# A change to a kernel

A Trainium2 kernel in Tile for eight cores. Each change is traced through the code before it is run; then its result is given, and at the end why.

## The inputs

From the reference program:

~~~python
D_MODEL = 1024
BATCH = 1
SEQ = 512
DEPTH = 1
PLE_DIM = 256
CONV_CH = 512
CONV_WIDTH = 31
ATTN_HEADS = 4
ATTN_HD = 64
ATTN_VD = 2 * ATTN_HD
ATTN_QK = ATTN_HEADS * 2 * ATTN_HD
ATTN_W = ATTN_HEADS * ATTN_VD
POOL_CH = 512
POOL_WINDOWS = (2, 4, 8, 16)
POOL_GROUPS = 4
POOL_GC = POOL_CH // POOL_GROUPS
N_BRANCH = 3
D_FF = 4 * D_MODEL
REL_BUCKETS = 32
REL_MAX_DIST = 128
Q_BLOCK = 128
EPS = 1e-6
IN_SPLITS = (CONV_CH, CONV_CH, ATTN_QK, ATTN_QK, ATTN_W, POOL_CH, N_BRANCH * D_MODEL)
D_IN = CONV_CH * 2 + ATTN_QK * 2 + ATTN_W + POOL_CH + N_BRANCH * D_MODEL
kernel_name = "hybrid_gated_conv_diffattn_pool_block"
_drawn_inputs = setup_float32
def setup_float32(seed: int = 0) -> dict:
    key = jax.random.key(0)
    ks = jax.random.split(key, 32)
    f32 = jnp.float32
    def nrm(k, shape, fan_in):
        return jax.random.normal(k, shape, f32) * (fan_in ** -0.5)
    def gain(k, shape):
        return 1.0 + 0.05 * jax.random.normal(k, shape, f32)
    def small(k, shape):
        return 0.02 * jax.random.normal(k, shape, f32)
    L = DEPTH
    return {
        "x": jax.random.normal(ks[0], (BATCH, SEQ, D_MODEL), f32),
        "p": jax.random.normal(ks[1], (DEPTH, BATCH, SEQ, PLE_DIM), f32),
        "rel_bias": 0.5 * jax.random.normal(ks[2], (REL_BUCKETS, ATTN_HEADS), f32),
        "g_pre_mix": gain(ks[3], (L, D_MODEL)),
        "w_in": nrm(ks[4], (L, D_MODEL, D_IN), D_MODEL),
        "conv_dw_w": nrm(ks[5], (L, CONV_WIDTH, 1, CONV_CH), CONV_WIDTH),
        "conv_dw_b": small(ks[6], (L, CONV_CH)),
        "conv_ln_g": gain(ks[7], (L, CONV_CH)),
        "conv_ln_b": small(ks[8], (L, CONV_CH)),
        "w_conv_out": nrm(ks[9], (L, CONV_CH, D_MODEL), CONV_CH),
        "lam_p": 0.1 * jax.random.normal(ks[10], (L, 4, ATTN_HD), f32),
        "subln_g": gain(ks[11], (L, ATTN_VD)),
        "w_attn_out": nrm(ks[12], (L, ATTN_W, D_MODEL), ATTN_W),
        "pool_w": nrm(ks[13], (L, POOL_GROUPS, POOL_GC, POOL_GC), POOL_GC),
        "pool_scale": gain(ks[14], (L, POOL_CH)),
        "w_pool_out": nrm(ks[15], (L, POOL_CH, D_MODEL), POOL_CH),
        "w_out": nrm(ks[16], (L, D_MODEL, D_MODEL), D_MODEL),
        "g_post_mix": gain(ks[17], (L, D_MODEL)),
        "g_pre_mlp": gain(ks[18], (L, D_MODEL)),
        "w_mlp_in": nrm(ks[19], (L, D_MODEL, D_FF), D_MODEL),
        "w_mlp_out": nrm(ks[20], (L, D_FF, D_MODEL), D_FF),
        "g_post_mlp": gain(ks[21], (L, D_MODEL)),
        "w_ple_proj": nrm(ks[22], (L, PLE_DIM, D_MODEL), PLE_DIM),
        "w_ple_gate": nrm(ks[23], (L, D_MODEL, D_MODEL), D_MODEL),
    }
def setup_float32(seed=0):
    import zlib
    import numpy as np
    out = dict(_drawn_inputs(seed))
    spreads = {}
    factors = {'conv_dw_b': 3.995, 'conv_ln_g': 2.897, 'conv_ln_b': 8.0}
    for name, (base, spread) in spreads.items():
        noise = np.random.default_rng([zlib.crc32(name.encode()), seed]).standard_normal(out[name].shape)
        drawn = base * np.exp(spread * noise) if base else spread * noise
        out[name] = __import__('jax').numpy.asarray(drawn.astype(out[name].dtype))
    for name, factor in factors.items():
        out[name] = (out[name] * factor).astype(out[name].dtype)
    return out
def setup_inputs():
    return {k: jnp.asarray(v).astype(jnp.bfloat16) for k, v in setup_float32(0).items()}
~~~

## The kernel

This version passes the check below. Parts that the changes do not touch are left out, as marked.

~~~python
import ml_dtypes
import numpy as np
import concourse.tile as tile
from concourse import bass, mybir
from concourse.libnrt import PhysicalAddress, get_dma_mask_from_physical
from concourse.replica_groups import logical_to_physical_core_id
BF = mybir.dt.bfloat16
F = mybir.dt.float32
A = mybir.AluOpType
AF = mybir.ActivationFunctionType
AX = mybir.AxisListType
S = 512
D = 1024
EPS = 1e-6
ALL = ("core_a", "core_b", "hbm")
OFF_CA, OFF_CB, OFF_Q, OFF_K, OFF_V, OFF_PU, OFF_GL = 0, 512, 1024, 1536, 2048, 2560, 3072
def input_shard_spec():
    return {
        "x": (None, ALL, None),
        "p": (None, None, ALL, None),
        "rel_bias": (None, ("core_a", "core_b")),
        "pool_scale": (None, ("core_a", "core_b")),
        "conv_dw_w": (None, None, None, ALL),
        "conv_dw_b": (None, ALL),
        "w_mlp_in": (None, None, ALL),
        "w_mlp_out": (None, ALL, None),
    }
def _bucket(n):
    if n < 16:
        return n
    v = np.float32(np.log(np.float32(n) / np.float32(16))) / np.float32(np.log(128 / 16)) * np.float32(16)
    return min(16 + int(v), 31)
# ... lines 33 to 52 left out
    bands = np.zeros((8, 128, 272), np.float32)
    for core in range(8):
# ... lines 55 to 66 left out
def kernel(tc, ins, outs):
    nc = tc.nc
    V, SC, PE, GP, SY = nc.vector, nc.scalar, nc.tensor, nc.gpsimd, nc.sync
# ... lines 70 to 73 left out
    c_dr = nc.inline_tensor(c_np, name="cstb")
    bands_dr = nc.inline_tensor(bands_np, name="bands")
    hank = nc.dram_tensor("hankel", [1, 384], BF, kind="Internal")
    sync_dep = mybir.DependencyInfo(mybir.DependencyClass.Sync, mybir.DependencyReason.DATA)
    with tc.sbuf_pool(name="sb", bufs=1) as sb, tc.psum_pool(name="ps", bufs=8) as ps:
        def bank(nm, dt=F):
            return ps.tile([128, 512 if dt == F else 1024], dt, name=nm, tag="bk")
        def T(nm, shape, dt=BF, **kw):
            return sb.tile(shape, dt, name=nm, **kw)
        def tmp(nm):
            return sb.tile([128, 512], F, name=nm, tag="tmp", bufs=3)
        h_src = [T(f"hs{i}", [128, 128]) for i in range(4)]
        h_all = [T(f"ha{i}", [128, 8, 128]) for i in range(4)]
        g_src, g_all = [T(f"gs{i}", [128, 8, 64]) for i in range(3)], T("g_all", [128, 8, 192])
        u_src, u_all = T("u_src", [128, 8, 64]), T("u_all", [128, 8, 64])
        p_src, p_all = T("p_src", [128, 8, 64]), T("p_all", [128, 8, 64])
        o_src, o_all = T("o_src", [128, 8, 64]), T("o_all", [128, 8, 64])
        x1_src = [T(f"x1s{i}", [128, 128]) for i in range(4)]
        x1_all = [T(f"x1a{i}", [128, 8, 128]) for i in range(4)]
        f_src = [T(f"fs{i}", [128, 8, 128 if i < 3 else 64]) for i in range(5)]
        f_all = [T(f"fa{i}", [128, 8, 128 if i < 3 else 64]) for i in range(5)]
        y_src = [T(f"ys{i}", [128, 256]) for i in range(2)]
        y_all = [T(f"ya{i}", [128, 8, 256]) for i in range(2)]
        recv = [*h_all, g_all, u_all, p_all, o_all, *x1_all, *f_all, *y_all]
        with tc.collective(replica_groups=groups, shared_outs=[r[:] for r in recv], sems=len(recv) + 3) as cc, tc.manual_schedule():
            sems = list(cc.sems)
            def a2a(dst, src):
                sem = sems.pop()
                inc = cc.remote_dma_broadcast_einops(dst[:], src, remote_sem=sem, rearrange="R p S f -> S p R f")
                cc.wait_inc(sem, inc, acquire=[dst[:]])
            def gather(dst, src):
                sem = sems.pop()
                inc = cc.remote_dma_broadcast_einops(dst[:], src, remote_sem=sem, repeat="R p f -> S p R f")
                cc.wait_inc(sem, inc, acquire=[dst[:]])
            def memset(nm, shape, v, dt=BF):
                t = T(nm, shape, dt)
                V.memset(t[:], v)
                return t
            b3 = lambda ap, k: ap.rearrange("p (k t) -> p k t", k=k)
            bc = lambda ap, k: ap.unsqueeze(1).to_broadcast([128, k, 64])
            bt = lambda ap, k: ap.unsqueeze(2).to_broadcast([128, k, 64])
            xo, gpre, csa, oh = T("xo", [128, 512]), T("gpre", [128, 512]), T("csa", [128, 320]), T("oh", [33, 384])
            SY.dma_start(out=xo[:], in_=ins["x"][0].rearrange("t (h c) -> (t h) c", h=2))
            SC.preload_act_table_set("natural_log_exp_and_others")
            SC.dma_start(out=csa[:], in_=a_dr[:, 0:320])
            SC.dma_start(out=gpre[:], in_=bass.AP(ins["g_pre_mix"], 0, [[0, 64], [512, 2], [1, 512]]))
            pid = SY.partition_id()
            ident, e2, e2h = csa[:, 0:128], csa[:, 128:256], csa[:, 256:320]
            eh = memset("eh", [128, 2], -0.5, F)
            eps1 = memset("eps1", [128, 1], EPS, F)
            SC.dma_start(out=oh[:], in_=a_dr[0:33, 320:704])
            up = memset("up", [128, 544], 0.0)
            rel = memset("rel", [33, 1], 1.0)
            taps = memset("taps", [16, 128], 0.0)
            rows = memset("rows", [64, 128], 0.0)
            GP.dma_start(out=rel[0:32, :], in_=ins["rel_bias"][:, :])
            GP.dma_start(out=taps[0:16, 0:64], in_=ins["conv_dw_w"][0, 0:31:2, 0, :])
            GP.dma_start(out=taps[0:15, 64:128], in_=ins["conv_dw_w"][0, 1:31:2, 0, :])
            w_in = ins["w_in"][0].rearrange("(k p) f -> p k f", p=128)
            w_in6 = w_in[:, :, 0:3072].rearrange("p k (c f) -> p k c f", c=6)
            wqk, wc = T("wqk", [128, 8, 2, 64]), T("wc", [128, 8, 2, 64])
            wvp, wgl = T("wvp", [128, 8, 192]), T("wgl", [128, 8, 384])
            cst, bands, hsb = T("cst", [128, 384]), T("bands_sb", [128, 272]), T("hsb", [128, 256])
            anti, e_even, e_odd = cst[:, 0:128], cst[:, 128:256], cst[:, 256:384]
            for i in range(2):
                SY.dma_start(out=wqk[:, :, i, :], in_=w_in6[:, :, 2 + i, bass.ds(pid * 64, 64)])
            for i in range(2):
                SY.dma_start(out=wc[:, :, i, :], in_=w_in6[:, :, i, bass.ds(pid * 64, 64)])
            warm = bank("warm")
            def heat(n):
                for _ in range(n):
                    PE.matmul(warm[:], lhsT=up[:, 0:128], rhs=up[:, 0:512], start=True, stop=True)
            heat(5)
            npow = [0]
            def power(o, i, n, scale=None, after=None):
                npow[0] += 1
                rows_ = o.shape[0]
                v = T(f"pw{npow[0]}", [128, n], F)
                if scale is None:
                    V.tensor_scalar(v[0:rows_, :], i, EPS, None, op0=A.add)
                else:
                    V.tensor_scalar(v[0:rows_, :], i, scale, EPS, op0=A.mult, op1=A.add)
                GP.tensor_tensor(o, v[0:rows_, :], eh[0:rows_, 0:n], op=A.pow)
                if after is not None:
                    V.tensor_scalar(o, o, after, None, op0=A.mult)
            xsq, msh = T("xsq", [128, 512]), T("msh", [128, 1], F)
            SC.activation(xsq[:], xo[:], AF.Square, scale=1.0 / 32, accum_out=msh[:])
            pairf = T("pairf", [128, 128], F)
            V.tensor_copy(pairf[:], e2)
            ms_ps = bank("ms_ps")
            PE.matmul(ms_ps[:, 0:1], lhsT=pairf[:], rhs=msh[:], start=True, stop=True)
            rsx = T("rsx", [128, 1], F)
            SC.activation(rsx[:], ms_ps[:, 0:1], AF.Ln, bias=eps1[:])
            SC.activation(rsx[:], rsx[:], AF.Exp, scale=-0.5)
            xg = T("xg", [128, 512])
            V.tensor_tensor(xg[:], xo[:], gpre[:], op=A.mult)
            dgx = T("dgx", [128, 128])
            V.tensor_scalar(dgx[:], ident, rsx[:], None, op0=A.mult)
            heat(1)
            b_ps = bank("b_ps")
            PE.matmul(b_ps[0:1, 0:384], lhsT=rel[:], rhs=oh[:], start=True, stop=True)
            b_row = T("b_row", [1, 384])
            SC.copy(b_row[:], b_ps[0:1, 0:384])
            SC.dma_start(out=hank[:, :], in_=b_row[:])
            ht_ps = bank("ht_ps")
            for c in range(4):
                PE.matmul(ht_ps[:, c * 128:(c + 1) * 128], lhsT=xg[:, c * 128:(c + 1) * 128], rhs=dgx[:], start=True, stop=True)
            for c in range(4):
                src = ht_ps[:, c * 128:(c + 1) * 128].rearrange("p (t h) -> p h t", h=2)
                dst = h_src[c][:].rearrange("p (h t) -> p h t", h=2)
                if c % 2:
                    SC.copy(dst, src)
                else:
                    hs_ins = V.tensor_copy(dst, src)
            SC.preload_act_table_set("exp_and_others")
            for c in range(4):
                gather(h_all[c], h_src[c][:])
            h_of = lambda k: h_all[k % 4][:, :, (k // 4) * 64:(k // 4) * 64 + 64]
            korder = (0, 4, 1, 5, 2, 6, 3, 7)
            ld = SY.dma_start(out=cst[:], in_=c_dr[:, :])
            tc.add_manual_dep(ld.ins, hs_ins.ins.name, sync_dep, reason="exchanges first")
            SY.dma_start(out=hsb[:], in_=bass.AP(hank, 0, [[1, 128], [1, 256]]))
            SY.dma_start(out=wvp[:, :, 128:192], in_=w_in6[:, :, 5, bass.ds(pid * 64, 64)])
            w_last = SY.dma_start(out=wvp[:, :, 0:128], in_=w_in[:, :, bass.ds((pid // 2) * 128 + OFF_V, 128)])
            pw = T("pw", [64, 128])
            SY.dma_start(out=pw[:], in_=ins["pool_w"][0].rearrange("g c d -> (g c) d")[bass.ds(pid * 64, 64), :])
            SY.dma_start(out=bands[:], in_=bands_dr[bass.ds(pid, 1), :, :].rearrange("a p f -> (a p) f"))
            spot, r0 = {}, 0
            for nm in ("conv_dw_b", "conv_ln_g", "conv_ln_b", "pool_scale", "subln_g", "g_post_mix", "g_pre_mlp", "g_post_mlp"):
                if nm == "conv_dw_b":
                    n = 1
                    GP.dma_start(out=rows[0:1, 0:64], in_=ins[nm][0:1, :])
                else:
                    n = ins[nm].shape[1] // 128
                    GP.dma_start(out=rows[r0:r0 + n, :], in_=ins[nm][0].rearrange("(k p) -> k p", p=128))
                spot[nm] = (r0, r0 + n)
                r0 += n
            lamp = T("lamp", [128, 4, 64])
            GP.dma_start(out=lamp[:].rearrange("p a b -> p (a b)"),
                         in_=ins["lam_p"][0].rearrange("a b -> (a b)").unsqueeze(0).partition_broadcast(128).rearrange("p a f -> p (a f)"))
            p_own = T("p_own", [64, 256])
            for t in y_all:
                GP.memset(t[:], 0.0)
            flight = [w_last]
            def held(ins_, n=3):
                if len(flight) >= n:
                    tc.add_manual_dep(ins_.ins, flight[-n].ins.name, sync_dep, reason="keep the DMA queue short")
                flight.append(ins_)
            def load_w(nm, src, kt, n, step, depth=3):
                w = T(nm, [128, kt, n])
                v = src.rearrange("(k p) f -> p k f", p=128)
                for i in range(0, kt, step):
                    held(SY.dma_start(out=w[:, i:i + step, :], in_=v[:, i:i + step, :]), depth)
                return w
            v_gl = w_in[:, :, bass.ds(pid * 384 + OFF_GL, 384)]
            for i in range(0, 8, 2):
                held(SY.dma_start(out=wgl[:, i:i + 2, :], in_=v_gl[:, i:i + 2, :]), 4)
            wpo = load_w("wpo", ins["w_pool_out"][0], 4, D, 1, 4)
            wco = load_w("wco", ins["w_conv_out"][0], 4, D, 1, 4)
# ... lines 233 to 236 left out
            def load_wo(pieces, after=None, n=3):
                for kk, c in pieces:
                    ld = SY.dma_start(out=wo[:, kk:kk + 4, c:c + 256], in_=wo_v[:, kk:kk + 4, c:c + 256])
                    if after is not None:
                        tc.add_manual_dep(ld.ins, after.ins.name, sync_dep, reason="exchanges first")
                    after = None
                    held(ld, n)
# ... lines 244 to 246 left out
            def load_gate(r, n=3):
                for k in r:
                    held(SY.dma_start(out=wpg[:, k, :], in_=wpg_v[:, k, :]), n)
            def load_rest(after):
                w2_v = ins["w_mlp_out"][0].rearrange("(k p) f -> p k f", p=128)
                for k in (4, 6):
                    ld = SY.dma_start(out=w1[:, k:k + 2, :], in_=w1_v[:, k:k + 2, :])
                    if k == 4:
                        tc.add_manual_dep(ld.ins, after.ins.name, sync_dep, reason="exchanges first")
                    held(ld)
                for k in range(4):
                    held(SY.dma_start(out=w2[:, k, :], in_=w2_v[:, k, :]))
                load_gate(range(1, 8))
            qT, kT = memset("qT", [128, S], 0.0), memset("kT", [128, S], 0.0)
            neg512, ones1 = memset("neg512", [128, 128], -1.0 / 512), memset("ones1", [128, 128], 1.0)
            c512, c128 = memset("c512", [128, 1], 1.0 / 512), memset("c128", [128, 1], 1.0 / 128)
# ... lines 263 to 268 left out
            V.tensor_copy(wt[:], tp_ps[:, 0:16])
            dg = T("dg", [128, 16, 64])
            V.tensor_tensor(dg[:], e2h.unsqueeze(1).to_broadcast([128, 16, 64]),
                            wt[:].unsqueeze(2).to_broadcast([128, 16, 64]), op=A.mult)
            xT_ps = bank("xT_ps", BF)
            for c in range(4):
                PE.transpose(xT_ps[:, c * 128:(c + 1) * 128], xo[:, c * 128:(c + 1) * 128], ident)
            xT = T("xT", [128, 512])
            V.tensor_copy(xT[:].rearrange("p (h c t) -> p c h t", h=2, c=4), xT_ps[:, 0:512].rearrange("p (c t h) -> p c h t", h=2, c=4))
            heat(1)
            def block(t, w, m0, m1, r):
                for i in r:
                    PE.matmul(t[:], lhsT=w[:, korder[i], m0:m1], rhs=h_of(korder[i]), start=i == 0, stop=i == 7)
            wqk_f, wc_f = wqk[:].rearrange("p k c f -> p k (c f)"), wc[:].rearrange("p k c f -> p k (c f)")
            qk, cab = bank("qk"), bank("cab")
            for w, t, r in ((wqk_f, qk, (0, 2)), (wc_f, cab, (0, 2)), (wqk_f, qk, (2, 8))):
                block(t, w, 0, 128, range(*r))
            SC.activation(qT[0:64, :], qk[0:64, :], AF.Copy, scale=0.125)
            V.tensor_copy(kT[0:64, :], qk[64:128, :])
            block(cab, wc_f, 0, 128, range(2, 8))
            nm, pr, sm, rc, dgi, s_ps = {}, {}, {}, {}, {}, {}
            def scores(i):
                n = (i + 1) * 128
                s_ps[i] = s = bank("s_ps")
                PE.matmul(s[:, 0:n], lhsT=qT[:, i * 128:(i + 1) * 128], rhs=kT[:, 0:n], start=True, stop=False)
                if i:
                    PE.matmul(s[:, n - 256:n], lhsT=anti, rhs=hsb[:], start=False, stop=True)
                else:
                    PE.matmul(s[:, 0:128], lhsT=anti, rhs=hsb[:, 128:256], start=False, stop=True)
            def rowmax(i):
                n = (i + 1) * 128
                nm[i] = T(f"nm{i}", [128, 1], F)
                V.tensor_reduce(nm[i][:], s_ps[i][:, 0:n], axis=AX.X, op=A.max, negate=True)
            def expo(i):
                n = (i + 1) * 128
                pr[i], sm[i] = T(f"pr{i}", [128, n]), T(f"sm{i}", [128, 1], F)
                SC.activation(pr[i][:], s_ps[i][:, 0:n], AF.Exp, bias=nm[i][:], accum_out=sm[i][:])
            def recip(i):
                rc[i], dgi[i] = T(f"rc{i}", [128, 1], F), T(f"dg{i}", [128, 128])
                V.reciprocal(rc[i][:], sm[i][:])
                V.tensor_scalar(dgi[i][:], ident, rc[i][:], None, op0=A.mult)
            for i in (3, 2, 1, 0):
                scores(i)
            cth = T("cth", [64, S])
            SC.activation(cth[:], cab[64:128, :], AF.Tanh, scale=0.5)
            rowmax(3)
            expo(3)
            V.scalar_tensor_tensor(up[0:64, 30:542], cth[:], 1.0, cab[0:64, :], op0=A.add, op1=A.mult)
            V.tensor_copy(up[64:128, 29:541], up[0:64, 30:542])
            for i in (2, 1, 0):
                rowmax(i)
                expo(i)
                recip(i + 1)
            vp = T("vp", [128, 4, 192])
            vps = {}
            def vp_mm(t):
                vps[t] = bank("vp_ps")
                for i, k in enumerate(korder):
                    for hh in range(2):
                        PE.matmul(vps[t][hh * 64:hh * 64 + 64, 0:192], lhsT=h_of(k)[:, 2 * t + hh, :], rhs=wvp[:, k, :], start=i == 0, stop=i == 7)
            vp_mm(0)
            rt_ps = bank("rt_ps", BF)
            PE.transpose(rt_ps[:, 0:64], rows[:], ident[0:64, 0:64])
            vp_mm(1)
            recip(0)
            cols = T("cols", [128, 64], F)
            V.tensor_copy(cols[:], rt_ps[:, 0:64])
            V.tensor_copy(vp[:, 0, :], vps[0][:, 0:192])
            V.tensor_copy(vp[:, 1, :], vps[1][:, 0:192])
            col = lambda nm: cols[:, spot[nm][0]:spot[nm][1]]
            cv = bank("cv")
            for j in range(16):
                h2 = (j % 2) * 64
                PE.matmul(cv[h2:h2 + 64, :], lhsT=dg[:, j, :], rhs=up[:, 2 * j:2 * j + 512], start=j < 2, stop=j >= 14)
            SC.activation(u_src[:].rearrange("p s t -> p (s t)"), cv[:], AF.Identity, bias=col("conv_dw_b"))
            a2a(u_all, u_src[:])
            lngh, g08 = T("lngh", [128, 8], F), T("g08", [128, 1], F)
            V.tensor_scalar(lngh[:], cols[:, spot["conv_ln_g"][0]:spot["conv_ln_b"][1]], 0.5, None, op0=A.mult)
            V.tensor_scalar(g08[:], col("subln_g"), 0.8, None, op0=A.mult)
            lprod, lsum = T("lprod", [128, 2, 64], F), T("lsum", [128, 2], F)
            V.tensor_tensor(lprod[:], lamp[:, 0:4:2, :], lamp[:, 1:4:2, :], op=A.mult)
            V.reduce_sum(lsum[:], lprod[:], axis=AX.X)
            lexp, nlam = T("lexp", [128, 2], F), T("nlam", [128, 1], F)
            SC.activation(lexp[:], lsum[:], AF.Exp)
            V.tensor_scalar(nlam[:], lexp[:, 1:2], lexp[:, 0:1], -0.2, op0=A.subtract, op1=A.add)
            pts, pt = {}, {}
            def p_mm(i):
                pts[i] = bank("pt_ps")
                for j in range(i + 1):
                    PE.matmul(pts[i][:, j * 128:(j + 1) * 128], lhsT=pr[i][:, j * 128:(j + 1) * 128], rhs=dgi[i][:], start=True, stop=True)
            def p_ev(i):
                n = (i + 1) * 128
                pt[i] = T(f"pt{i}", [128, n])
                if i % 2:
                    SC.copy(pt[i][:], pts[i][:, 0:n])
                else:
                    V.tensor_copy(pt[i][:], pts[i][:, 0:n])
            o_ps = bank("o_ps")
            def pv(i):
                for j in range(i + 1):
                    PE.matmul(o_ps[:, i * 128:(i + 1) * 128], lhsT=vp[:, j, 0:128], rhs=pt[i][:, j * 128:(j + 1) * 128], start=j == 0, stop=j == i)
            p_mm(3)
            p_ev(3)
            vp_mm(2)
            V.tensor_copy(vp[:, 2, :], vps[2][:, 0:192])
            p_mm(2)
            p_ev(2)
            vp_mm(3)
            V.tensor_copy(vp[:, 3, :], vps[3][:, 0:192])
            p_mm(1)
            p_ev(1)
            p_mm(0)
            p_ev(0)
            pv(2)
            pv(1)
            pv(0)
            pv(3)
            usum = T("usum", [128, 64])
            with nc.allow_low_precision("mean operand"):
                V.tensor_reduce(usum[:], u_all[:].rearrange("p r t -> p t r"), axis=AX.X, op=A.add)
            V.tensor_copy(o_src[:].rearrange("p s t -> p (s t)"), o_ps[:])
            a2a(o_all, o_src[:])
            pp = bank("pp")
            for j in range(4):
                bd = bands[:, 0:128] if j else bands[:, 144:272]
                PE.matmul(pp[0:64, j * 128:(j + 1) * 128], lhsT=vp[:, j, 128:192], rhs=bd, start=True, stop=j == 0)
                if j:
                    PE.matmul(pp[0:64, j * 128:j * 128 + 16], lhsT=vp[:, j - 1, 128:192], rhs=bands[:, 128:144], start=False, stop=True)
            p_mix = T("p_mix", [64, 512])
            SC.copy(p_mix[:], pp[0:64, :])
            def bcast(nm, r, by=None):
                d = T(nm + "_d", [64, 64])
                V.tensor_scalar(d[:], ident[0:64, 0:64], r, None, op0=A.mult)
                t = bank(nm)
                PE.matmul(t[:, 0:64], lhsT=by[:] if by is not None else ones1[0:64, :], rhs=d[:], start=True, stop=True)
                return t[:, 0:64]
            gl = {}
            def gate_mm(i, r):
                if i not in gl:
                    gl[i] = bank("gl")
                block(gl[i], wgl, i * 128, (i + 1) * 128, r)
            def gate_act(i):
                act = SC.activation(g_src[i][:], gl[i][:].rearrange("p (s t) -> p s t", s=8), AF.Tanh, scale=0.5)
                sem, dst = sems.pop(), g_all[:, :, i * 64:(i + 1) * 64]
                inc = cc.remote_dma_broadcast_einops(dst, g_src[i][:], remote_sem=sem, rearrange="R p S f -> S p R f")
                cc.wait_inc(sem, inc, acquire=[dst])
                return act
            gate_mm(0, range(4))
            p2 = bank("p2")
            PE.matmul(p2[:], lhsT=pw[:], rhs=p_mix[:], start=True, stop=True)
            SC.activation(p_src[:].rearrange("p s t -> p (s t)"), p2[:], AF.Copy, scale=col("pool_scale"))
            a2a(p_all, p_src[:])
            xc = bank("xc")
            for i in range(4):
                o = xc[:, i * 64:(i + 1) * 64]
                PE.matmul(o, lhsT=e_even, rhs=u_all[:, 2 * i, :], start=True, stop=False)
                PE.matmul(o, lhsT=e_odd, rhs=u_all[:, 2 * i + 1, :], start=False, stop=False)
                PE.matmul(o, lhsT=neg512[:], rhs=usum[:], start=False, stop=True)
            sqc, xcs = T("sqc", [128, 256]), T("xcs", [128, 256], F)
# ... lines 428 to 473 left out
            def project(t, w, act, kt, r=range(8), d0=0):
                for d in r:
                    for k in range(kt):
                        PE.matmul(t[:, (d - d0) * 64:(d - d0 + 1) * 64], lhsT=w[:, k, d * 128:(d + 1) * 128], rhs=act[:, k * 64:(k + 1) * 64], start=k == 0, stop=k == kt - 1)
# ... lines 478 to 495 left out
            def gated(i, m, o, t):
                V.tensor_tensor(m[:, hf[i]], gates[:, o + i * 256:o + 256 + i * 256], t, op=A.mult)
            def plus(i, o, a, b):
                V.tensor_tensor(o[:, hf[i]], a[:, hf[i]], b[:, hf[i]], op=A.add)
# ... lines 500 to 511 left out
            def mo_stat(q):
                for k in (2 * q, 2 * q + 1):
                    PE.matmul(ss[:, 0:64], lhsT=c1024b[:], rhs=msq[:, k * 64:(k + 1) * 64], start=k == 0, stop=k == 7)
            def mo_mm(q, ks):
                for k in ks:
                    for d in (2 * q, 2 * q + 1):
                        PE.matmul(mo[q][:, (d % 2) * 64:(d % 2) * 64 + 64], lhsT=wo[:, k, d * 128:(d + 1) * 128], rhs=mg[:, k * 64:(k + 1) * 64], start=k == 0 and d % 2 == 0, stop=k == 7 and d % 2 == 1)
            def w1_gain(r):
                for k in r:
                    V.tensor_scalar(w1[:, k, :], w1[:, k, :], col("g_pre_mlp")[:, k:k + 1], None, op0=A.mult)
# ... lines 522 to 546 left out
            for k in range(2):
                for hh in range(2):
                    PE.matmul(pj[hh * 64:hh * 64 + 64, :], lhsT=pT[:, k * 64:(k + 1) * 64], rhs=wpp[:, k, hh * 512:(hh + 1) * 512], start=k == 0, stop=k == 1)
            for i in range(4):
                sl = slice(i * 128, (i + 1) * 128)
                V.tensor_tensor(b3(t1[:, sl], 2), b3(mgp[:, sl], 2), bc(r1b[:], 2), op=A.mult)
                x1_ins = V.tensor_tensor(x1_src[i][:], t1[:, sl], xT[:, sl], op=A.add)
                gather(x1_all[i], x1_src[i][:])
            load_rest(x1_ins)
            w1_gain(range(2, 4))
            SC.activation(pjs[:], pj[:], AF.Copy, scale=0.5)
            x1g = tmp("x1g")
            def x1_gate(r):
                for k in r:
                    for hh in range(2):
                        PE.matmul(x1g_ps[hh * 64:hh * 64 + 64, :], lhsT=blk(x1_src, k), rhs=wpg[:, k, hh * 512:(hh + 1) * 512], start=k == 0, stop=k == 7)
            x1g_ps = bank("x1g_ps")
            x1_gate(range(1))
            x1t_ps, s2 = bank("x1t_ps", BF), bank("s2")
            def x1_tr(r):
                for k in r:
                    hh = (k // 4) * 64
                    PE.transpose(x1t_ps[hh:hh + 64, (k % 4) * 128:(k % 4 + 1) * 128], blk(x1_src, k), ident)
            x1_tr(range(4))
            for i in range(4):
                SC.activation(x1sq[:, i * 128:(i + 1) * 128], x1_src[i][:], AF.Square)
            xs2 = xcs
            GP.tensor_tensor(xs2[:], x1sq[:, 0:256], x1sq[:, 256:512], op=A.add)
            for n in (128, 64):
                GP.tensor_tensor(xs2[:, 0:n], xs2[:, 0:n], xs2[:, n:2 * n], op=A.add)
            SC.preload_act_table_set("exp_and_others")
            a_sb = T("a_sb", [128, 4, 512])
            hid = [bank(f"hid{b}") for b in range(4)]
            def h_mm(b, k):
                rhs = x1_all[k // 2][:, :, (k % 2) * 64:(k % 2) * 64 + 64]
                PE.matmul(hid[b][:], lhsT=w1[:, k, b * 128:(b + 1) * 128], rhs=rhs, start=k == 0, stop=k == 7)
            for k in range(4):
                for b in range(4):
                    h_mm(b, k)
                if k == 1:
                    x1_tr(range(4, 8))
            V.tensor_tensor(c1[:], x1t_ps[:, 0:512], pjs[:], op=A.add)
            w1_gain(range(4, 8))
            for b in range(4):
                for k in range(4, 8):
                    h_mm(b, k)
                rl = sb.tile([128, 512], BF, name="rl", bufs=2)
                SC.activation(rl[:], hid[b][:], AF.Relu)
                V.tensor_tensor(a_sb[:, b, :], rl[:], rl[:], op=A.mult)
            for hh in (0, 64):
                PE.matmul(s2[hh:hh + 64, 0:1], lhsT=xs2[:, 0:64], rhs=c1024f[:], start=True, stop=True)
            v2, e3 = T("v2", [128, 1], F), T("e3", [128, 1], F)
            V.tensor_scalar(v2[:], s2[:, 0:1], EPS, None, op0=A.add)
            V.scalar_tensor_tensor(e3[:], v2[:], EPS, v2[:], op0=A.mult, op1=A.mult)
            fsq, fg = T("fsq", [128, 512]), T("fg", [128, 512])
            fsum = {}
# ... lines 603 to 621 left out
            def f_red(i):
                n = 64 * len(pieces[i])
                if i < 4:
                    t = T("fsum", [128, 128], F, bufs=2)
                    V.tensor_reduce(t[:, 0:n], f_all[i][:].rearrange("p r f -> p f r"), axis=AX.X, op=A.add)
                else:
                    t = bank("fsum")
                    for r in range(8):
                        PE.matmul(t[:, 0:n], lhsT=ident, rhs=f_all[i][:, r, :], start=r == 0, stop=r == 7)
                fst[i] = t
            def f_post(i):
                n, o, t = 64 * len(pieces[i]), pieces[i][0] * 64, fst[i]
                SC.activation(fsq[:, o:o + n], t[:, 0:n], AF.Square)
                V.tensor_tensor(b3(fg[:, o:o + n], n // 64), b3(t[:, 0:n], n // 64), bt(col("g_post_mlp")[:, pieces[i][0]:pieces[i][-1] + 1], n // 64), op=A.mult)
            def f_stat(i):
                for k in pieces[i]:
                    for hh in (0, 64):
                        PE.matmul(s3[hh:hh + 64, 0:1], lhsT=fsq[:, k * 64:(k + 1) * 64], rhs=c1024[:], start=k == 0, stop=k == 7)
            def f_gate(i, halves=(0, 1)):
                for q in halves:
                    for k in pieces[i]:
                        for hh in range(2):
                            c = hh * 512 + q * 256
                            PE.matmul(fgg[q][hh * 64:hh * 64 + 64, 0:256], lhsT=fg[:, k * 64:(k + 1) * 64], rhs=wpg[:, k, c:c + 256], start=k == 0, stop=k == 7)
            def f_tr(i):
                for k in pieces[i]:
                    hh = (k // 4) * 64
                    PE.transpose(fgt[hh:hh + 64, (k % 4) * 128:(k % 4 + 1) * 128], fg[:, k * 64:(k + 1) * 64], ident)
            def f_use(i):
                f_stat(i)
                f_gate(i)
                f_tr(i)
# ... lines 654 to 679 left out
            v3, r3 = T("v3", [128, 1], F), T("r3", [128, 1], F)
            V.tensor_scalar(v3[:], s3[:, 0:1], e3[:], None, op0=A.add)
            GP.tensor_tensor(r3[:], v3[:], eh[:, 0:1], op=A.pow)
            f_tr(4)
            x1_gate(range(4, 8))
            for q in range(2):
                SC.copy(x1g[:, q * 256:(q + 1) * 256], x1g_ps[:, q * 256:(q + 1) * 256])
                for i in (3, 4):
                    f_gate(i, (q,))
            pre, gt, pr2, x2 = tmp("pre"), T("gt", [128, 512]), T("pr2y", [128, 512]), T("x2", [128, 512])
            fs_ = m3
            hv = [slice(0, 256), slice(256, 512)]
            for i, sl in enumerate(hv):
                SC.activation(fs_[:, sl], fgt[:, sl], AF.Copy, scale=r3[:])
                GP.tensor_tensor(x2[:, sl], fs_[:, sl], c1[:, sl], op=A.add)
                V.scalar_tensor_tensor(pre[:, sl], fgg[i][:, 0:256], r3[:], x1g[:, sl], op0=A.mult, op1=A.add)
            ov = out[0].rearrange("(r t) (h n) -> h t r n", t=64, h=2)
            for i, sl in enumerate(hv):
                SC.activation(gt[:, sl], pre[:, sl], AF.Tanh, scale=0.5)
                V.tensor_tensor(pr2[:, sl], gt[:, sl], pjs[:, sl], op=A.mult)
                V.tensor_tensor(y_src[i][:], pr2[:, sl], x2[:, sl], op=A.add)
            y_sems = [sems.pop() for _ in range(2)]
            for arm in tc.SwitchCoreId([mybir.EngineType.Pool], n=256):
                me = arm.logical % 8
                core = [PhysicalAddress.from_phys(logical_to_physical_core_id(arm.logical - me + r, arm.node_id_4), node_id=arm.node_id_4) for r in range(8)]
                masks = [get_dma_mask_from_physical(c.phys, core[0].phys) for c in core]
                for i in range(2):
                    if me:
                        cc.remote_dma(y_all[i][:, me, :], y_src[i][:], remote_sem=y_sems[i], pid=core[0].pnc, routing_id=core[0].rid, dma_engine_mask=masks[me])
                    else:
                        cc.wait_inc(y_sems[i], sum(bin(m).count("1") for m in masks[1:]), acquire=[y_all[i][:]])
            for i, sl in enumerate(hv):
                for hh in range(2):
                    GP.dma_start(out=out[0, 0:64, hh * 512 + sl.start:hh * 512 + sl.stop], in_=y_src[i][hh * 64:hh * 64 + 64, :])
            for i, sl in enumerate(hv):
                for hh in range(2):
                    (SC if hh else SY).dma_start(out=ov[hh][:, 1:8, sl], in_=y_all[i][hh * 64:hh * 64 + 64, 1:8, :])
~~~

## The check

Each version is built for the chip and then run in the instruction-level simulator with its race detector on. The run must end, and the outputs must be finite and agree with the reference within bounds. A version can fail by a data race, a semaphore race, a deadlock, NaN or inf, wrong values, a read of memory that it has not written, or a refusal by the build. The simulator fills memory that was never written with NaN and refuses most reads of bytes that still belong to an earlier tile. Tile gives a tile its slot at its first write; tiles of one tag take their slots in the order in which the code first writes them, while other ready work may be reordered; a deadlock over slots is found when the kernel is built. The race detector takes semaphore waits and drains, with what follows from them, as order. Queue order serves between TensorE's matmuls and transposes, except in the row-tile case below; on another engine it does not order a compute instruction's write after an earlier compute instruction's read, whatever the distance. It also counts as data races, when nothing orders them, two engines on one PSUM bank and 32-partition quadrant, reads included; two matmuls from different row tiles of one tiling mode into one bank and quadrant; and two Pool instructions in which different Q7 cores both read or both write the same 16 partitions, the cores being counted from each operand's start partition. A wait on an engine's compute instruction covers its earlier compute instructions. Most reads of SBUF or PSUM bytes last written under another tensor's name are refused, padding included.

## Change 1, to the kernel above

~~~diff
--- before.py
+++ after.py
@@ -94,7 +94,8 @@
         f_all = [T(f"fa{i}", [128, 8, 128 if i < 3 else 64]) for i in range(5)]
         y_src = [T(f"ys{i}", [128, 256]) for i in range(2)]
         y_all = [T(f"ya{i}", [128, 8, 256]) for i in range(2)]
-        recv = [*h_all, g_all, u_all, p_all, o_all, *x1_all, *f_all, *y_all]
+        vp, vw = T("vp", [128, 2, 4, 64]), T("vw", [128, 2, 4, 64])
+        recv = [vp, *h_all, g_all, u_all, p_all, o_all, *x1_all, *f_all, *y_all]
         with tc.collective(replica_groups=groups, shared_outs=[r[:] for r in recv], sems=len(recv) + 3) as cc, tc.manual_schedule():
             sems = list(cc.sems)
             def a2a(dst, src):
@@ -109,6 +110,11 @@
                 t = T(nm, shape, dt)
                 V.memset(t[:], v)
                 return t
+            def arms():
+                for arm in tc.SwitchCoreId([mybir.EngineType.Pool], n=256):
+                    me = arm.logical % 8
+                    core = [PhysicalAddress.from_phys(logical_to_physical_core_id(arm.logical - me + r, arm.node_id_4), node_id=arm.node_id_4) for r in range(8)]
+                    yield me, core, lambda i, j: get_dma_mask_from_physical(core[i].phys, core[j].phys)
             b3 = lambda ap, k: ap.rearrange("p (k t) -> p k t", k=k)
             bc = lambda ap, k: ap.unsqueeze(1).to_broadcast([128, k, 64])
             bt = lambda ap, k: ap.unsqueeze(2).to_broadcast([128, k, 64])
@@ -132,7 +138,7 @@
             w_in = ins["w_in"][0].rearrange("(k p) f -> p k f", p=128)
             w_in6 = w_in[:, :, 0:3072].rearrange("p k (c f) -> p k c f", c=6)
             wqk, wc = T("wqk", [128, 8, 2, 64]), T("wc", [128, 8, 2, 64])
-            wvp, wgl = T("wvp", [128, 8, 192]), T("wgl", [128, 8, 384])
+            wvp, wgl = T("wvp", [128, 8, 128]), T("wgl", [128, 8, 384])
             cst, bands, hsb = T("cst", [128, 384]), T("bands_sb", [128, 272]), T("hsb", [128, 256])
             anti, e_even, e_odd = cst[:, 0:128], cst[:, 128:256], cst[:, 256:384]
             for i in range(2):
@@ -193,8 +199,8 @@
             ld = SY.dma_start(out=cst[:], in_=c_dr[:, :])
             tc.add_manual_dep(ld.ins, hs_ins.ins.name, sync_dep, reason="exchanges first")
             SY.dma_start(out=hsb[:], in_=bass.AP(hank, 0, [[1, 128], [1, 256]]))
-            SY.dma_start(out=wvp[:, :, 128:192], in_=w_in6[:, :, 5, bass.ds(pid * 64, 64)])
-            w_last = SY.dma_start(out=wvp[:, :, 0:128], in_=w_in[:, :, bass.ds((pid // 2) * 128 + OFF_V, 128)])
+            SY.dma_start(out=wvp[:, :, 0:64], in_=w_in6[:, :, 4, bass.ds(pid * 64, 64)])
+            w_last = SY.dma_start(out=wvp[:, :, 64:128], in_=w_in6[:, :, 5, bass.ds(pid * 64, 64)])
             pw = T("pw", [64, 128])
             SY.dma_start(out=pw[:], in_=ins["pool_w"][0].rearrange("g c d -> (g c) d")[bass.ds(pid * 64, 64), :])
             SY.dma_start(out=bands[:], in_=bands_dr[bass.ds(pid, 1), :, :].rearrange("a p f -> (a p) f"))
@@ -212,8 +218,6 @@
             GP.dma_start(out=lamp[:].rearrange("p a b -> p (a b)"),
                          in_=ins["lam_p"][0].rearrange("a b -> (a b)").unsqueeze(0).partition_broadcast(128).rearrange("p a f -> p (a f)"))
             p_own = T("p_own", [64, 256])
-            for t in y_all:
-                GP.memset(t[:], 0.0)
             flight = [w_last]
             def held(ins_, n=3):
                 if len(flight) >= n:
@@ -283,9 +287,10 @@
             qk, cab = bank("qk"), bank("cab")
             for w, t, r in ((wqk_f, qk, (0, 2)), (wc_f, cab, (0, 2)), (wqk_f, qk, (2, 8))):
                 block(t, w, 0, 128, range(*r))
-            SC.activation(qT[0:64, :], qk[0:64, :], AF.Copy, scale=0.125)
-            V.tensor_copy(kT[0:64, :], qk[64:128, :])
-            block(cab, wc_f, 0, 128, range(2, 8))
+            SC.copy(kT[0:64, :], qk[64:128, :])
+            for lo, hi in ((384, 512), (0, 384)):
+                SC.activation(qT[0:64, lo:hi], qk[0:64, lo:hi], AF.Copy, scale=0.125)
+            block(cab, wc_f, 0, 128, range(2, 6))
             nm, pr, sm, rc, dgi, s_ps = {}, {}, {}, {}, {}, {}
             def scores(i):
                 n = (i + 1) * 128
@@ -307,50 +312,49 @@
                 rc[i], dgi[i] = T(f"rc{i}", [128, 1], F), T(f"dg{i}", [128, 128])
                 V.reciprocal(rc[i][:], sm[i][:])
                 V.tensor_scalar(dgi[i][:], ident, rc[i][:], None, op0=A.mult)
-            for i in (3, 2, 1, 0):
+            scores(3)
+            block(cab, wc_f, 0, 128, range(6, 8))
+            for i in (2, 1, 0):
                 scores(i)
             cth = T("cth", [64, S])
+            rowmax(3)
             SC.activation(cth[:], cab[64:128, :], AF.Tanh, scale=0.5)
-            rowmax(3)
             expo(3)
+            def v_mm(t):
+                vps = bank("vp_ps")
+                for i, k in enumerate(korder):
+                    for hh in range(2):
+                        PE.matmul(vps[hh * 64:hh * 64 + 64, 0:128], lhsT=h_of(k)[:, 2 * t + hh, :], rhs=wvp[:, k, :], start=i == 0, stop=i == 7)
+                V.tensor_copy(vw[:, :, t, :], vps[:, 0:128].rearrange("p (a b) -> p a b", a=2))
             V.scalar_tensor_tensor(up[0:64, 30:542], cth[:], 1.0, cab[0:64, :], op0=A.add, op1=A.mult)
             V.tensor_copy(up[64:128, 29:541], up[0:64, 30:542])
-            for i in (2, 1, 0):
-                rowmax(i)
-                expo(i)
-                recip(i + 1)
-            vp = T("vp", [128, 4, 192])
-            vps = {}
-            def vp_mm(t):
-                vps[t] = bank("vp_ps")
-                for i, k in enumerate(korder):
-                    for hh in range(2):
-                        PE.matmul(vps[t][hh * 64:hh * 64 + 64, 0:192], lhsT=h_of(k)[:, 2 * t + hh, :], rhs=wvp[:, k, :], start=i == 0, stop=i == 7)
-            vp_mm(0)
+            v_mm(0)
+            rowmax(2)
+            expo(2)
+            v_mm(1)
+            recip(3)
+            rowmax(1)
+            expo(1)
+            v_mm(2)
+            recip(2)
+            v_mm(3)
+            v_sem = sems.pop()
+            for me, core, mask in arms():
+                half = lambda r: vp[:, r % 2, :, :].rearrange("p a b -> p (a b)")
+                own = vw[:, 0, :, :].rearrange("p a b -> p (a b)")
+                mate = me ^ 1
+                cc.remote_dma(half(me), own, remote_sem=v_sem, pid=core[mate].pnc, routing_id=core[mate].rid, dma_engine_mask=mask(me, mate))
+                GP.tensor_copy(half(me), own)
+                cc.wait_inc(v_sem, bin(mask(mate, me)).count("1"), acquire=[half(mate)])
+            rowmax(0)
+            expo(0)
+            recip(1)
+            recip(0)
             rt_ps = bank("rt_ps", BF)
             PE.transpose(rt_ps[:, 0:64], rows[:], ident[0:64, 0:64])
-            vp_mm(1)
-            recip(0)
             cols = T("cols", [128, 64], F)
             V.tensor_copy(cols[:], rt_ps[:, 0:64])
-            V.tensor_copy(vp[:, 0, :], vps[0][:, 0:192])
-            V.tensor_copy(vp[:, 1, :], vps[1][:, 0:192])
             col = lambda nm: cols[:, spot[nm][0]:spot[nm][1]]
-            cv = bank("cv")
-            for j in range(16):
-                h2 = (j % 2) * 64
-                PE.matmul(cv[h2:h2 + 64, :], lhsT=dg[:, j, :], rhs=up[:, 2 * j:2 * j + 512], start=j < 2, stop=j >= 14)
-            SC.activation(u_src[:].rearrange("p s t -> p (s t)"), cv[:], AF.Identity, bias=col("conv_dw_b"))
-            a2a(u_all, u_src[:])
-            lngh, g08 = T("lngh", [128, 8], F), T("g08", [128, 1], F)
-            V.tensor_scalar(lngh[:], cols[:, spot["conv_ln_g"][0]:spot["conv_ln_b"][1]], 0.5, None, op0=A.mult)
-            V.tensor_scalar(g08[:], col("subln_g"), 0.8, None, op0=A.mult)
-            lprod, lsum = T("lprod", [128, 2, 64], F), T("lsum", [128, 2], F)
-            V.tensor_tensor(lprod[:], lamp[:, 0:4:2, :], lamp[:, 1:4:2, :], op=A.mult)
-            V.reduce_sum(lsum[:], lprod[:], axis=AX.X)
-            lexp, nlam = T("lexp", [128, 2], F), T("nlam", [128, 1], F)
-            SC.activation(lexp[:], lsum[:], AF.Exp)
-            V.tensor_scalar(nlam[:], lexp[:, 1:2], lexp[:, 0:1], -0.2, op0=A.subtract, op1=A.add)
             pts, pt = {}, {}
             def p_mm(i):
                 pts[i] = bank("pt_ps")
@@ -363,22 +367,30 @@
                     SC.copy(pt[i][:], pts[i][:, 0:n])
                 else:
                     V.tensor_copy(pt[i][:], pts[i][:, 0:n])
+            p_mm(3)
+            p_ev(3)
+            cv = bank("cv")
+            for j in range(16):
+                h2 = (j % 2) * 64
+                PE.matmul(cv[h2:h2 + 64, :], lhsT=dg[:, j, :], rhs=up[:, 2 * j:2 * j + 512], start=j < 2, stop=j >= 14)
+            for i in (2, 1, 0):
+                p_mm(i)
+                p_ev(i)
+            SC.activation(u_src[:].rearrange("p s t -> p (s t)"), cv[:], AF.Identity, bias=col("conv_dw_b"))
+            a2a(u_all, u_src[:])
+            lngh, g08 = T("lngh", [128, 8], F), T("g08", [128, 1], F)
+            V.tensor_scalar(lngh[:], cols[:, spot["conv_ln_g"][0]:spot["conv_ln_b"][1]], 0.5, None, op0=A.mult)
+            V.tensor_scalar(g08[:], col("subln_g"), 0.8, None, op0=A.mult)
+            lprod, lsum = T("lprod", [128, 2, 64], F), T("lsum", [128, 2], F)
+            V.tensor_tensor(lprod[:], lamp[:, 0:4:2, :], lamp[:, 1:4:2, :], op=A.mult)
+            V.reduce_sum(lsum[:], lprod[:], axis=AX.X)
+            lexp, nlam = T("lexp", [128, 2], F), T("nlam", [128, 1], F)
+            SC.activation(lexp[:], lsum[:], AF.Exp)
+            V.tensor_scalar(nlam[:], lexp[:, 1:2], lexp[:, 0:1], -0.2, op0=A.subtract, op1=A.add)
             o_ps = bank("o_ps")
             def pv(i):
-                for j in range(i + 1):
-                    PE.matmul(o_ps[:, i * 128:(i + 1) * 128], lhsT=vp[:, j, 0:128], rhs=pt[i][:, j * 128:(j + 1) * 128], start=j == 0, stop=j == i)
-            p_mm(3)
-            p_ev(3)
-            vp_mm(2)
-            V.tensor_copy(vp[:, 2, :], vps[2][:, 0:192])
-            p_mm(2)
-            p_ev(2)
-            vp_mm(3)
-            V.tensor_copy(vp[:, 3, :], vps[3][:, 0:192])
-            p_mm(1)
-            p_ev(1)
-            p_mm(0)
-            p_ev(0)
+                for j, h in [(j, h) for j in range(i + 1) for h in range(2)]:
+                    PE.matmul(o_ps[h * 64:h * 64 + 64, i * 128:(i + 1) * 128], lhsT=vp[:, h, j, :], rhs=pt[i][:, j * 128:(j + 1) * 128], start=j == 0, stop=j == i)
             pv(2)
             pv(1)
             pv(0)
@@ -391,9 +403,9 @@
             pp = bank("pp")
             for j in range(4):
                 bd = bands[:, 0:128] if j else bands[:, 144:272]
-                PE.matmul(pp[0:64, j * 128:(j + 1) * 128], lhsT=vp[:, j, 128:192], rhs=bd, start=True, stop=j == 0)
+                PE.matmul(pp[0:64, j * 128:(j + 1) * 128], lhsT=vw[:, 1, j, :], rhs=bd, start=True, stop=j == 0)
                 if j:
-                    PE.matmul(pp[0:64, j * 128:j * 128 + 16], lhsT=vp[:, j - 1, 128:192], rhs=bands[:, 128:144], start=False, stop=True)
+                    PE.matmul(pp[0:64, j * 128:j * 128 + 16], lhsT=vw[:, 1, j - 1, :], rhs=bands[:, 128:144], start=False, stop=True)
             p_mix = T("p_mix", [64, 512])
             SC.copy(p_mix[:], pp[0:64, :])
             def bcast(nm, r, by=None):
@@ -574,6 +586,8 @@
             GP.tensor_tensor(xs2[:], x1sq[:, 0:256], x1sq[:, 256:512], op=A.add)
             for n in (128, 64):
                 GP.tensor_tensor(xs2[:, 0:n], xs2[:, 0:n], xs2[:, n:2 * n], op=A.add)
+            for t in y_all:
+                GP.memset(t[:], 0.0)
             SC.preload_act_table_set("exp_and_others")
             a_sb = T("a_sb", [128, 4, 512])
             hid = [bank(f"hid{b}") for b in range(4)]
@@ -699,15 +713,12 @@
                 V.tensor_tensor(pr2[:, sl], gt[:, sl], pjs[:, sl], op=A.mult)
                 V.tensor_tensor(y_src[i][:], pr2[:, sl], x2[:, sl], op=A.add)
             y_sems = [sems.pop() for _ in range(2)]
-            for arm in tc.SwitchCoreId([mybir.EngineType.Pool], n=256):
-                me = arm.logical % 8
-                core = [PhysicalAddress.from_phys(logical_to_physical_core_id(arm.logical - me + r, arm.node_id_4), node_id=arm.node_id_4) for r in range(8)]
-                masks = [get_dma_mask_from_physical(c.phys, core[0].phys) for c in core]
+            for me, core, mask in arms():
                 for i in range(2):
                     if me:
-                        cc.remote_dma(y_all[i][:, me, :], y_src[i][:], remote_sem=y_sems[i], pid=core[0].pnc, routing_id=core[0].rid, dma_engine_mask=masks[me])
+                        cc.remote_dma(y_all[i][:, me, :], y_src[i][:], remote_sem=y_sems[i], pid=core[0].pnc, routing_id=core[0].rid, dma_engine_mask=mask(me, 0))
                     else:
-                        cc.wait_inc(y_sems[i], sum(bin(m).count("1") for m in masks[1:]), acquire=[y_all[i][:]])
+                        cc.wait_inc(y_sems[i], sum(bin(mask(r, 0)).count("1") for r in range(1, 8)), acquire=[y_all[i][:]])
             for i, sl in enumerate(hv):
                 for hh in range(2):
                     GP.dma_start(out=out[0, 0:64, hh * 512 + sl.start:hh * 512 + sl.stop], in_=y_src[i][hh * 64:hh * 64 + 64, :])
~~~

### Trace

1. The hunks in order.
- `vp` becomes [128, 2, 4, 64] and heads `recv`; `vw` has the same shape and stays local; `sems=len(recv) + 3` grows by one.
- `arms()` wraps `SwitchCoreId`, yielding `me, core` and a mask function.
- `wvp` shrinks to 128 columns, with two new loads.
- The `y_all` memsets leave the prologue.
- `kT` moves to ACT; `qT` is written in two pieces; the `cab` block is split at 2, 6, 8.
- Scores, `rowmax`, `expo`, `recip` and V projections are reordered; `v_mm` fills `vw`; a pair exchange on Pool fills `vp`.
- `cv`, `u_src` and the `p_mm` calls are reordered; `pv` runs per half `h`; `pp` reads `vw`.
- The `y_all` memsets reappear after the `xs2` adds.
- The final `y` exchange uses `arms()`.

2. Column arithmetic. `w_in6[:, :, 4, pid*64…]` starts at 4·512 + 64·pid = `OFF_V` + 64·pid; chunk 5 starts at 2560 = `OFF_PU`. Old core 5 loaded V columns (5//2)·128 = 256..383. Now core 4 computes 256..319, core 5 computes 320..383. `half(r)` is `vp[:, r % 2]`, so half 0 holds core 4's columns and half 1 core 5's, on both cores. The old channel order is kept. Core 0 pairs with 1, core 7 with 6 through `me ^ 1`.

3. Semaphore counts. `recv` had 4+4+4+5+2 = 19 entries and the pool 22 semaphores; now 20 and 23, with one additional `sems.pop()`. Does the wait match what arrives? Core 4 sends with `mask(4, 5)`; core 5 waits for the popcount of `mask(mate, me)` = `mask(4, 5)`. The argument order is source, destination, as in the old `masks[me]`. Each core has one sender on `v_sem`, and nothing else increments it. The counts agree.

4. Can the exchange hang? Each arm runs send, local `GP.tensor_copy`, then wait. The send precedes the wait on both sides, and needs only `vw`, filled by V copies whose matmuls come earlier. No instruction before the send needs the mate's V. No cycle exists. The lambda `mask` closes over the generator's `core`, but is called inside the same arm, before `core` is rebound.

5. Does anything race on `vp`? The local copy writes half `me%2`, the incoming DMA writes the other half: 4·64·2 = 512 bytes each, disjoint. Nothing earlier touches `vp`, so an early arrival overwrites no live access. `pv` reads after the Pool copy and after `wait_inc(..., acquire=[half(mate)])`. Both the send and the copy only read `vw[:, 0]`; after `v_mm(3)` nothing writes it. Copy and operands lie in SBUF from partition 0, legal for Pool; the Trainium skill's PSUM page bars Pool from PSUM only.

6. `v_mm`. At t=0, 1, 2 and 3 the 16 matmuls write partitions 0..63 and 64..127, columns 0..127, K=128: one row tile, two column tiles. `start` at i=0 for each `hh` clears only its own quadrants, so the second does not disturb the first. The copy views [128, 128] as [128, 2, 64], matching `vw[:, :, t, :]`. Four trips write all of `vw`, so neither `pp` nor the send meets unwritten bytes.

7. `pv(3)`: j=0..3, h alternating; output h·64..h·64+63, columns 384..511. Could the start of h=1 lose h=0's sum? By the skill's PSUM page, `first_mm` clears bits in the bank only over the quadrants written. h=0 owns quadrants 0-1, h=1 quadrants 2-3. Each `pv(i)` finishes before the next, so completed columns keep their data. `stop=j == i` falls on the last j of both halves.

8. Banks over eight slots. Visible order from `warm` (with one `tp_ps`): qk 7, cab 8, s3..s0 9..12, four `vp_ps` 13..16, rt 17, pt3 18, cv 19, pt2 20, pt1 21, pt0 22, o_ps 23, pp 24. Eight back from tile 16 is cab, whose last reader, the `up` operation, is written before `v_mm(0)`. Eight back from tile 17 is the bank that `expo(3)` reads; from 18 `expo(2)`; 19 `expo(1)`; 20 `expo(0)`; 23 the copy of `v_mm(2)`. Every release is written before its request and waits on no later PE work.

9. Score chain. `kT[0:64]` and both `qT` pieces are fully written before `scores(2)`; `scores(3)` reads only qT 384..511 plus kT. The zero upper halves remain from the memsets. The `cab` group runs 0..2, 2..6, 6..8 with start at i=0 and stop at i=7, other banks in between. `rowmax` precedes each `expo`, and `recip` runs for 3, 2, 1, 0, all before their `p_mm`. `cols` precedes `u_src`. `cth` on ACT waits only for PE.

10. The moved memsets. Is core 0's zeroing possibly after a peer's y arrival? A peer's `y_src` needs `r3`, which needs `s3`, which needs `f_all` from every core, core 0 included. Core 0's f pieces derive from `hid`, all written after the memset; the f sends lie in left-out lines. If they are issued on Pool, as `remote_dma` is here, the memset precedes them on that queue. Whether an explicit semaphore edge also carries that order cannot be read from the printed lines; the dataflow leaves the whole MLP and several f exchanges between. On cores 1..7 the memset still writes the blocks that `out` later reads, and no peer writes there. On core 0, blocks 1..7 come from seven peers.

11. Final exchange: for core 0 the wait sums `mask(r, 0)`, r=1..7, equal to the old `masks[1:]`; the senders use `mask(me, 0)`. Unchanged in value.

12. Space falls: `wvp` loses 1024 bytes per partition, `vp`+`vw` take 2048 against 1536.

13. Weighing: the riskiest new access is the mate's remote write into `vp`, closed by `cc.wait_inc(v_sem, ..., acquire=[half(mate)])` before `pv`. The remaining doubt is the late `y_all` memset against peers' y writes, a possible data race only if the f exchange gives the detector no order. The forecast is that the version passes.

Verdict before the run: it passes the check (chance of passing: 77 in 100).

### Result

The version failed with a data race.

~~~text
concourse.bass_interp.WorkerRaceCondition: Worker process crashed during simulation: 1 (exit code 1)
Worker 1 raised bass_rust.RaceCondition: Multi-core race on ya0_138: prior op issued by core 0, current op issued by core 2 (detected on core 0)
WRITE(ya0_138) without proper synchronization with prior op WRITE(ya0_138) which is core 0 Pool instruction #24, but this WRITE is only synchronized with core 0 Pool instructions through #23.
Prior Instruction I-1723 :  PL Memset out=[dt.bfloat16@ya0_138_set:[[2048, 128], [1, 2048]]] mode=Const constant=0  update:S[Pool_88]++1 layer=timed_kernel
Current Instruction I-1992 :  PL RemoteDMAHostgenTriggerAnt wait:S[monotonic_255]>=R[Pool_monotonic_255_cnt] out=[dt.bfloat16@ya0_138_set+512:[[2048, 128], [1, 256]]] in=[dt.bfloat16@ys0_136_set:[[256, 128], [1, 256]]] local_sem_update=SyncUpdate(sync_type='semaphore', id=144, ant_name='DMAHOSTGEN1_88', update_mode='sem-add-imm', update_value=16, update_reg=None) dma_engine_masks=[65535] alu_ops=[0] n_srcs=[1] n_dsts=[1] dst_core_ids=[4] dst_routing_ids=[0] dst_write_sems=[103] dst_write_sem_names=['collective_2_88'] src_core_ids=[256] src_read_sems=[256] src_read_sem_names=['']  layer=timed_k [cut]
Prior Instruction Traceback:
File "kernel.py", line 590, in kernel
GP.memset(t[:], 0.0)
Current Instruction Traceback:
File "kernel.py", line 719, in kernel
cc.remote_dma(y_all[i][:, me, :], y_src[i][:], remote_sem=y_sems[i], pid=core[0].pnc, routing_id=core[0].rid, dma_engine_mask=mask(me, 0))
~~~

## Trying a fix

Core 2's send into block 2 of core 0's `ya0_138` (element offset 512) knows core 0's Pool only through #23; the memset at line 590 is #24. The change moved `GP.memset(t[:], 0.0)` behind the `xs2` adds, so #23 is likely the last add. The `s2` matmuls wait for that add; PE work behind them likely yields the f pieces, whose exchange carries #23 to the peers. Nothing waits for a memset behind it, and Pool queue position is no completion. Core 0's `ya1` memset has the same slip. Trace steps 10 and 13 left this open. A repair can put both memsets under a count that core 0 passes on. Placing them before the adds does so, and keeps them out of the prologue.

~~~diff
--- before.py
+++ after.py
@@ -584,9 +584,9 @@
                 SC.activation(x1sq[:, i * 128:(i + 1) * 128], x1_src[i][:], AF.Square)
             xs2 = xcs
+            for t in y_all:
+                GP.memset(t[:], 0.0)
             GP.tensor_tensor(xs2[:], x1sq[:, 0:256], x1sq[:, 256:512], op=A.add)
             for n in (128, 64):
                 GP.tensor_tensor(xs2[:, 0:n], xs2[:, 0:n], xs2[:, n:2 * n], op=A.add)
-            for t in y_all:
-                GP.memset(t[:], 0.0)
             SC.preload_act_table_set("exp_and_others")
             a_sb = T("a_sb", [128, 4, 512])
~~~

With both memsets before the adds, the wait of `s2` on the last add covers them, and the order that reached #23 should now reach past both. No count, tile or space total changes. The risks are that the edge to #23 came from some other Pool instruction, that the scheduler moves the memsets, or that this race hid a later fault in the final exchange or the values. The message's exact boundary between #23 and #24 supports the placement. Chance of passing: 88 in 100.

The patched version passed the check.

The run confirms that both memsets, placed before the `xs2` adds, are ordered before the peers' writes; it was not run on a chip. It cures the fault with a real wait and gives up only the adds' freedom to run before the zeroing. The prologue would also do. "Nothing waits for a memset behind it" is too wide: core 0's output copies of `y_all` do, too late. The route through the f exchange was a guess at left-out lines.

## Why change 1 failed

The deciding rule is the check's: waits and drains give order, Pool queue order does not, and a wait on an engine's compute instruction covers its earlier compute ones. Before the change the zeroing stood in the prologue, so every later wait on core 0's Pool compute that reached the peers covered it. `r3` and `x2` are later Pool work, but no printed send from core 0 carries them to a peer.

On a chip the MLP and the f exchanges separate the memset from the peers' writes, so only the checker objects (not run).

The trace in hindsight. Step 10 visited the right place and left it open. It said "the memset precedes them on that queue" and that an explicit edge "cannot be read from the printed lines", then leaned on source position: `hid` being written after the memset orders nothing. The printed code allowed the question "who waits on this Pool instruction?" The adds have a reader in `lhsT=xs2[:, 0:64]`; the next printed reader of `y_all` on core 0 is the output copy. The patched version changes just that: the adds' reader now covers the zeroing. The Trainium skill's GPSIMD page says that completion holds back only what waits on the semaphore. Step 13 then ranked this race as a remaining doubt below the `vp` exchange.

Step 4 also treats `cc.wait_inc` as an instruction the arm runs; by default it only declares a count, and `acquire=` makes later accesses wait. Its verdict of no hang stands.

To carry over. When a local initialisation of a buffer that peers write is moved later, find a wait on it, or on a later compute instruction of the same engine, or a drain, whose order reaches the peers before their write. Program position and Pool queue order do not count for the checker.
